# A change to a kernel

A Trainium2 kernel in Tile. Each change is traced through the code before it is run; then its result is given, and at the end why.

## The inputs

From the reference program:

~~~python
D_MODEL = 1024
BATCH = 1
SEQ = 128
DEPTH = 2
DEC_BATCH = 1
DEC_SEQ = 512
PAST_LEN = 128
GRID_W = 64
EPS = 1e-6
MLA_HEADS = 8
MLA_NOPE = 64
MLA_ROPE = 32
MLA_QK = MLA_NOPE + MLA_ROPE
MLA_V = 64
MLA_Q_RANK = 384
MLA_KV_RANK = 256
MLA_WIDTH = MLA_HEADS * MLA_V
ROPE_THETA = 10000.0
ATTN_BLOCK = 128
GDN_HEADS = 4
GDN_DK = 128
GDN_DV = 128
GDN_KW = GDN_HEADS * GDN_DK
GDN_VW = GDN_HEADS * GDN_DV
GDN_CHUNK = 64
CONV_W = 5
CM_GROUPS = 4
CM_CHUNK = 128
CM_WIDTH = 512
CM_GW = CM_WIDTH // CM_GROUPS
N_BRANCH = 3
BRANCH_W = 512
SPLIT_SIZES = (MLA_Q_RANK, MLA_KV_RANK, MLA_ROPE, MLA_WIDTH,
               2 * GDN_KW + GDN_VW, 2 * GDN_HEADS, 2 * GDN_HEADS, GDN_VW,
               CM_WIDTH, CM_WIDTH, CM_WIDTH, N_BRANCH * D_MODEL)
D_IN = sum(SPLIT_SIZES)
kernel_name = "hybrid_mla_gdn_chunkmlp_prefix_diffusion_step"
~~~

The reference program's inputs, by name, type and shape:

~~~text
x_prompt: float32 [1, 128, 1024]
x_sample: float32 [1, 512, 1024]
cache_ckv: float32 [1, 2, 128, 256]
cache_krope: float32 [1, 2, 128, 32]
state_gdn: float32 [1, 2, 2, 4, 128, 128]
c: float32 [1, 1024]
c_ctx: float32 [1024]
norm_g: float32 [2, 1024]
w_mod: float32 [2, 1024, 3072]
b_mod: float32 [2, 3072]
w_in: float32 [2, 1024, 7856]
q_a_norm: float32 [2, 384]
w_uq: float32 [2, 384, 768]
kv_a_norm: float32 [2, 256]
w_ukv: float32 [2, 256, 1024]
q_norm: float32 [2, 96]
k_norm: float32 [2, 96]
conv_w: float32 [2, 5, 1536]
a_log: float32 [2, 2, 4]
dt_bias: float32 [2, 2, 4]
gdn_onorm: float32 [2, 128]
cm_ln_g: float32 [2, 512]
cm_ln_b: float32 [2, 512]
w_s: float32 [2, 4, 128, 128]
b_s: float32 [2, 4, 128]
w_branch: float32 [2, 3, 512, 1024]
w_o: float32 [2, 1024, 1024]
~~~

## The kernel

This version passes the check below. Parts that the changes do not touch are left out, as marked.

~~~python
from contextlib import ExitStack
import concourse.bass as bass
import concourse.tile as tile
from concourse import mybir
from concourse._compat import with_exitstack
F32 = mybir.dt.float32
F32R = mybir.dt.float32r
I32 = mybir.dt.int32
AF = mybir.ActivationFunctionType
ALU = mybir.AluOpType
AX = mybir.AxisListType
PSUM = bass.MemoryType.PSUM
P = 128
NT = 640
NL = 512
HF = 320
KM = 8
DEPTH = 2
NB = {"G": 13, "V": 3, "qkv": 8, "C": 5, "D": 6, "ld": 1, "th": 3, "iv": 8, "Q": 8, "R": 12, "raw": 3, "hi": 3, "lo": 3}
EPS = 1e-6
HP = 100000
QK_SCALE = 96.0 ** -0.5
GELU_C = 0.7978845608028654
GELU_A = 0.044715
B_CQ, B_CKV, B_ZA, B_QKV, B_ZB, B_CU, B_CV, B_ZC, B_GL = 0, 3, 5, 9, 21, 25, 29, 33, 37
BLOCK_COLS = (
# ... lines 27 to 30 left out
    + [2736 + 128 * j for j in range(4)]
    + [3248 + 128 * j for j in range(4)]
    + [3760 + 128 * j for j in range(4)]
    + [4272 + 128 * j for j in range(4)]
    + [4784 + 128 * j for j in range(24)]
)
class Kern:
    pass
@with_exitstack
def trunk_kernel(ctx: ExitStack, tc: tile.TileContext, a, o, depth=DEPTH, dump=None):
    nc = tc.nc
    V, S, G, PE = nc.vector, nc.scalar, nc.gpsimd, nc.tensor
    const = ctx.enter_context(tc.tile_pool(name="const", bufs=1))
    lay = ctx.enter_context(tc.tile_pool(name="lay", bufs=2))
    sb = ctx.enter_context(tc.tile_pool(name="sb", bufs=2))
    ps = ctx.enter_context(tc.tile_pool(name="ps", bufs=2, space=PSUM))
    uid = [0]
    def T(shape, tag, dt=F32, bufs=None, pool=None):
        uid[0] += 1
        kw = {} if bufs is None else {"bufs": bufs}
        return (pool or sb).tile(shape, dt, tag=tag, name=f"{tag}_{uid[0]}", **kw)
    def pdense():
        return T([P, 512], "dn", pool=ps, bufs=2)
    def p1():
        return T([P, 512], "mm", pool=ps, bufs=2)
    def p2():
        return T([P, 1024], "p2", pool=ps, bufs=2)
    def X(tag, shape, dt=F32):
        return T(shape, tag, dt, bufs=NB[tag])
    def rsqrt(v, y, w):
        V.tensor_scalar(w.bitcast(I32), v.bitcast(I32), 1, None, ALU.logical_shift_right)
        V.tensor_scalar(y.bitcast(I32), w.bitcast(I32), -1.0, float(0x5F3759DF), ALU.mult, ALU.add)
        for _ in range(3):
            V.tensor_tensor(w, v, y, ALU.mult)
            V.scalar_tensor_tensor(w, w, -0.5, y, ALU.mult, ALU.mult)
            V.scalar_tensor_tensor(y, w, 1.5, y, ALU.add, ALU.mult)
        return y
    def R(shape):
        return X("R", shape)
    def dbg(name, t):
        if dump and name in dump:
            nc.sync.dma_start(dump[name], t)
    def cload(name, shape):
        t = T(shape, "c_" + name, pool=const)
        nc.sync.dma_start(t, a[name])
        return t
    cc = cload("cc", [P, KM, 2])
    ident = cload("ident", [P, P])
    dram = ctx.enter_context(tc.tile_pool(name="dram", bufs=1, space=bass.MemoryType.DRAM))
    xt = [None] * KM
    xsrc = [a["xT"][:, k, :] for k in range(KM)]
    masks = T([P, 2, P], "c_masks", pool=const)
    LE, GE = range(2)
    ones = T([P, P], "c_ones", pool=const)
    V.memset(ones, 1.0)
    strict = T([P, 2, P], "c_strict", F32R, pool=const)
    m01 = T([P, 2], "c_m01", pool=const)
    halves = T([P, 2], "c_halves", pool=const)
    i16 = T([P, 16], "c_i16", pool=const)
    msk16 = T([P, 32], "c_msk16", pool=const)
    cos = T([P, 6, 32], "c_cos", pool=const)
    sin = T([P, 6, 32], "c_sin", pool=const)
    ropeT = T([P, NT], "c_ropeT", pool=const)
    s32 = T([P, KM, 32], "c_s32", pool=const)
    V.memset(s32, 0.0)
    cth = T([P, KM, 2], "c_cth", pool=const)
    S.activation(cth, cc, AF.Tanh, scale=0.5)
    V.scalar_tensor_tensor(cth, cth, 1.0, cc, ALU.add, ALU.mult)
    V.tensor_scalar(s32[:, :, 0:2], cth, 0.5, None, ALU.mult)
    def wload(src):
        w = X("raw", [P, 512])
        nc.sync.dma_start(w[:, 0 : src.shape[1]], src)
        return w
    def split_w(w, hi, lo):
        S.copy(hi, w)
        V.tensor_tensor(lo, w, hi, ALU.subtract)
    def wsplit(src, m=P):
        n = src.shape[1]
        w, hi, lo = wload(src), X("hi", [P, 512], F32R), X("lo", [P, 512], F32R)
        with tc.high_priority(HP):
            split_w(w[:, 0:n], hi[:, 0:n], lo[:, 0:n])
        return [(hi[:, c : c + m], lo[:, c : c + m]) for c in range(0, n, m)]
    def mm3(out, ah, al, bh, bl, start, stop):
        PE.matmul(out, ah, bh, start=start, stop=False)
        PE.matmul(out, ah, bl, start=False, stop=False)
        PE.matmul(out, al, bh, start=False, stop=stop)
    def dense(wk, xh, xl, evac, m=P):
        for hf in range(2):
            acc = pdense()
            cs = slice(hf * HF, hf * HF + HF)
            for k, (wh, wl) in enumerate(wk):
                mm3(acc[0:m, 0:HF], wh, wl, xh[k][:, cs], xl[k][:, cs], k == 0, k == len(wk) - 1)
            with tc.high_priority(HP):
                evac(acc[0:m, 0:HF], hf * HF, hf * HF + HF)
    def dense_side(blocks):
        acc = []
        for n in range(len(blocks)):
            if n == 0:
                acc.append((pdense(), pdense()))
            else:
                p_ = p2()
                acc.append((p_[:, 0:512], p_[:, 512:1024]))
        def run(xh, xl):
            for k in range(KM):
                for (wk, m, evac), ac in zip(blocks, acc):
                    for hf in range(2):
                        cs = slice(hf * HF, hf * HF + HF)
                        mm3(ac[hf][0:m, 0:HF], wk[k][0], wk[k][1], xh[k][:, cs], xl[k][:, cs], k == 0, k == KM - 1)
            for (wk, m, evac), ac in zip(blocks, acc):
                with tc.high_priority(HP):
                    for hf in range(2):
                        evac(ac[hf][0:m, 0:HF], hf * HF, hf * HF + HF)
        return run
    class Mod:
        def __init__(self, l):
            self.l = l
            self.bm = T([P, 24], "bmod", pool=lay)
            nc.sync.dma_start(self.bm, a["b_mod"][l])
            self.ng = T([P, KM], "normg", pool=lay)
            nc.sync.dma_start(self.ng, a["norm_g"][l])
            self.raw = T([P, 24, 2], "mod", pool=lay)
            self.sc = T([P, KM, 2], "scale", pool=lay)
            self.gate = T([P, KM, 2], "gate", pool=lay)
        def groups(self, gs, psum=p2):
            acc = psum()
            for k in range(KM):
                if k and k % 2 == 0:
                    yield
                for i, g in enumerate(gs):
                    w = X("G", [P, 512])
                    nc.sync.dma_start(w, a["w_mod"][self.l, g, k])
                    for h in range(2):
                        q = 2 * i + h
                        PE.matmul(acc[32 * q : 32 * q + 32, 0:256], s32[:, k, :], w[:, 256 * h : 256 * h + 256], start=(k == 0), stop=(k == KM - 1), tile_position=(0, 32 * q))
            rows = T([P, 256], "mrow", bufs=1)
            V.tensor_copy(rows, acc[:, 0:256])
            pm = p1()
            for b in range(2):
                PE.transpose(pm[:, b * P : (b + 1) * P], rows[:, b * P : (b + 1) * P], ident)
            for i, g in enumerate(gs):
                tiles = slice(4 * g, 4 * g + 4)
                m = self.raw[:, tiles, :]
                bc = lambda v: v.unsqueeze(2).broadcast_to([P, 4, 2])
                bm = bc(self.bm[:, tiles]).rearrange("p (h b) c -> p h b c", b=2)
                src = pm[:, 0:256].rearrange("p (b i h c) -> p i h b c", b=2, i=2, h=2)[:, i, :, :, 0:2]
                V.tensor_tensor(m.rearrange("p (h b) c -> p h b c", b=2), src, bm, ALU.add)
                ks = slice(4 * (g % 2), 4 * (g % 2) + 4)
                if g // 2 == 1:
                    V.scalar_tensor_tensor(self.sc[:, ks, :], m, 1.0, bc(self.ng[:, ks]), ALU.add, ALU.mult)
                if g // 2 == 2:
                    V.tensor_scalar(self.gate[:, ks, :], m, 0.25, None, ALU.mult)
            yield
    STREAMS = ((0, NL, 0), (NL, NT, 1))
    def norm_add(k):
        if k == 0:
            nsum[0] = X("C", [P, NT])
        sq = nsum[0] if k == 0 else X("C", [P, NT])
        S.activation(sq, xt[k], AF.Square)
        if 0 < k < KM - 1:
            V.tensor_tensor(nsum[0], nsum[0], sq, ALU.add)
        return sq
    def norm_end(sq):
        pn = p2()
        for n, s_ in enumerate((nsum[0], sq)):
# ... lines 195 to 208 left out
    def make_h(rs, md, k):
        n = X("qkv", [P, NT])
        hi = T([P, NT], f"hh{k}", F32R, bufs=1)
        lo = T([P, NT], f"hl{k}", F32R, bufs=1)
        for c0, c1, s in STREAMS:
            cs, shift = slice(c0, c1), md.raw[:, k, s : s + 1]
            V.scalar_tensor_tensor(n[:, cs], xt[k][:, cs], md.sc[:, k, s : s + 1], rs[:, cs], ALU.mult, ALU.mult)
            S.activation(hi[:, cs], n[:, cs], AF.Identity, bias=shift)
            V.scalar_tensor_tensor(lo[:, cs], n[:, cs], shift, hi[:, cs], ALU.add, ALU.subtract)
        return hi, lo
    def tanh2(psrc, tag="th"):
        t = X("th", [P, HF])
        S.activation(t, psrc, AF.Tanh, scale=0.5)
        return t
    def split2(f):
        hi = X("qkv", [P, NT], F32R)
        S.copy(hi, f)
        lo = X("qkv", [P, NT], F32R)
        V.tensor_tensor(lo, f, hi, ALU.subtract)
        return hi, lo
    def spill(t):
        uid[0] += 1
        d_ = dram.tile([P, NT], F32, tag=f"sp{uid[0]}", name=f"sp{uid[0]}")
        nc.sync.dma_start(d_, t)
        return d_
    mods = []
    nsum = [None]
    def first_weights(l):
        return wsplit(a["w_small"][l], 48), wsplit(a["w_in"][l, B_QKV, 0]) + wsplit(a["w_in"][l, B_QKV, 1])
    def layer(l, md, hh, hl, fill, early):
        K = Kern()
        def lvec(name, shape, src=None):
            t = T(shape, "l_" + name, pool=lay)
            nc.sync.dma_start(t, a[name][l] if src is None else src)
            return t
        def win(b, evac):
            dense(wsplit(a["w_in"][l, b, 0]) + wsplit(a["w_in"][l, b, 1]), hh, hl, evac)
        convw = lvec("conv_w", [P, 12, 5])
        onorm = lvec("gdn_onorm", [P, 1])
        def conv_buf():
            buf = X("C", [P, NT + 8])
            G.memset(buf[:, 0:2], 0.0)
            G.memset(buf[:, 514:518], 0.0)
            G.memset(buf[:, 646:648], 0.0)
            def evac(acc, c0, c1):
                if c0 == 0:
                    S.copy(buf[:, 2:322], acc)
                else:
                    S.copy(buf[:, 322:514], acc[:, 0:192])
                    S.copy(buf[:, 518:646], acc[:, 192:320])
            return buf, evac
        def conv_silu(j, buf, outs):
            cv = X("C", [P, 644])
            S.activation(cv, buf[:, 0:644], AF.Copy, scale=convw[:, j, 0:1])
            for w in range(1, 5):
                V.scalar_tensor_tensor(cv, buf[:, w : w + 644], convw[:, j, w : w + 1], cv, ALU.mult, ALU.add)
            th = X("C", [P, 644])
            S.activation(th, cv, AF.Tanh, scale=0.5)
            V.scalar_tensor_tensor(outs[0], th[:, 0:512], 1.0, cv[:, 0:512], ALU.add, ALU.mult)
            V.scalar_tensor_tensor(outs[1], th[:, 516:644], 1.0, cv[:, 516:644], ALU.add, ALU.mult)
        smallT = X("C", [48, NT])
        begun, ev_q = conv_buf()
        ws, wq = early or first_weights(l)
        dense_side([(ws, 48, lambda acc, c0, c1: V.tensor_copy(smallT[:, c0:c1], acc)), (wq, P, ev_q)])(hh, hl)
        if l == 0:
            late_constants()
        pt = p1()
        for t in range(5):
            PE.transpose(pt[:, 48 * t : 48 * t + 48], smallT[:, t * P : (t + 1) * P], ident[0:48, 0:48])
        tok = T([P, 5, 48], "tok", bufs=1)
        V.tensor_copy(tok, pt[:, 0:240].rearrange("p (a b) -> p a b", b=48))
        nc.sync.dma_start(o["new_krope"][l], tok[:, 4, 0:32])
        alog = lvec("a_log", [P, 8], a["a_log"][l].partition_broadcast(P))
        dtb = lvec("dt_bias", [P, 8], a["dt_bias"][l].partition_broadcast(P))
        nea = T([P, 8], "nea", bufs=1)
        S.activation(nea, alog, AF.Exp)
        V.tensor_scalar(nea, nea, -1.0, None, ALU.mult)
        bc58 = lambda v: v.unsqueeze(1).broadcast_to([P, 5, 8])
        xa = T([P, 5, 8], "g_xa", bufs=1)
        V.tensor_tensor(xa, tok[:, :, 32:40], bc58(dtb), ALU.add)
        ya = T([P, 5, 8], "g_ya", bufs=1)
        S.activation(ya, xa, AF.Abs)
        S.activation(ya, ya, AF.Exp, scale=-1.0)
# ... lines 292 to 297 left out
        acc = T([P, 5, 8], "g_acc", bufs=1)
# ... lines 299 to 322 left out
        E = T([P, 5, 5, 8], "g_E", bufs=1)
# ... lines 324 to 329 left out
        def qkv_head(h, begun=()):
            out = []
            for n, j in enumerate((h, 4 + h, 8 + h)):
                t = X("qkv", [P, 5, P])
                if n < len(begun):
                    buf = begun[n]
                else:
                    buf, evac = conv_buf()
                    win(B_QKV + j, evac)
                conv_silu(j, buf, (t[:, 0:4, :], t[:, 4, :]))
                out.append(t)
            return out
        def gdn_head(h, qT, kT, vT):
# ... lines 343 to 395 left out
            Y = inverse(Bc, br2)
# ... lines 397 to 400 left out
                dbg(f"Yb{l}", Y[1])
            vn = [X("V", [P, 5, P]), X("V", [P, 5, P])]
            z = X("V", [P, 5, P])
            st = []
            for d in range(2):
                s0 = T([P, P], "Q", bufs=NB["Q"])
                nc.sync.dma_start(s0, a["state"][l, d, h])
                st.append(s0)
            zdone = [0] * 5
            def vnew(d, t, rp):
                pvn = p1()
                PE.matmul(pvn[:, 0:P], Y[d][:, t, :], rp, start=True, stop=True)
                vs = None
                if t != (3, 0)[d]:
                    vs = X("Q", [P, P])
                    S.activation(vs, pvn[:, 0:P], AF.Copy, scale=res[:, d, t : t + 1])
                S.activation(vn[d][:, t, :], pvn[:, 0:P], AF.Copy, scale=br2[:, d, t : t + 1])
                return vs
            def att_out(t, acc_z):
                po = p1()
                PE.matmul(po[:, 0:P], at[0][:, t, :], vn[0][:, t, :], start=True, stop=False)
                PE.matmul(po[:, 0:P], at[1][:, t, :], vn[1][:, t, :], start=False, stop=True)
                if acc_z:
                    V.tensor_tensor(z[:, t, :], po[:, 0:P], z[:, t, :], ALU.add)
                else:
                    V.tensor_copy(z[:, t, :], po[:, 0:P])
            for d in range(2):
                vs = vnew(d, 4, vt[:, 4, :])
                pc = p1()
                PE.matmul(pc[:, 0:P], kt_[:, 4, :], vs, start=True, stop=True)
                sc_ = T([P, P], "Q", bufs=NB["Q"])
                S.copy(sc_, pc[:, 0:P])
                nc.sync.dma_start(o["new_state"][l, d, h], sc_)
            att_out(4, False)
            for step in range(4):
                for d in range(2):
                    t = step if d == 0 else 3 - step
                    col = 4 * d + h
                    pks = p1()
                    PE.matmul(pks[:, 0:P], kT[:, t, :], st[d], start=True, stop=True)
                    PE.matmul(pks[:, P : 2 * P], qT[:, t, :], st[d], start=True, stop=True)
                    rp = T([P, P], "Q", bufs=NB["Q"])
                    V.scalar_tensor_tensor(rp, pks[:, 0:P], nE[:, d, t, col : col + 1], vt[:, t, :], ALU.mult, ALU.add)
# ... lines 444 to 480 left out
        def inverse(B, br2):
# ... lines 482 to 492 left out
            MIR = [16 * (j // 16) + 15 - j % 16 for j in range(32)]
# ... lines 494 to 509 left out
            LT = X("iv", [P, 5, 32])
# ... lines 511 to 535 left out
            Y = [X("G", [P, 5, P]), X("G", [P, 5, P])]
            for d in range(2):
                G.memset(Y[d], 0.0)
            YT = X("iv", [P, 5, 64])
# ... lines 540 to 593 left out
        def silu_block(b, tag):
            zt = X(tag, [P, NT])
            def evac(acc, c0, c1):
                th = tanh2(acc)
                V.scalar_tensor_tensor(zt[:, c0:c1], th, 1.0, acc, ALU.add, ALU.mult)
            win(b, evac)
            return zt
        def gelu_block(b, tag):
            gt_ = T([P, NT], tag, bufs=1)
            def evac(acc, c0, c1):
                q_ = X("th", [P, HF])
                S.activation(q_, acc, AF.Square)
                V.scalar_tensor_tensor(q_, q_, 1.0 / GELU_A, acc, ALU.add, ALU.mult)
                S.activation(q_, q_, AF.Tanh, scale=GELU_C * GELU_A)
                V.scalar_tensor_tensor(gt_[:, c0:c1], q_, 1.0, acc, ALU.add, ALU.mult)
            win(b, evac)
            return gt_
        heads = [qkv_head(0, [begun]), qkv_head(1)]
        gd = [gdn_head(0, *heads[0])]
        next(gd[0])
        gd.append(gdn_head(1, *heads[1]))
        next(gd[1])
        next(gd[0])
        next(gd[0], None)
        gv = [gelu_block(B_CV + q, f"ya{q}") for q in range(4)]
        heads.append(qkv_head(2))
        gd.append(gdn_head(2, *heads[2]))
        next(gd[2])
        next(gd[1])
        next(gd[1], None)
        with tc.high_priority(HP):
            vnt = []
            mv = T([P, 5, 2], "mv", bufs=1)
            for t in range(5):
                pt = pdense()
                for q in range(4):
                    PE.transpose(pt[:, q * P : (q + 1) * P], gv[q][:, t * P : (t + 1) * P], ident)
# ... lines 631 to 634 left out
                S.copy(vx, pt)
                vnt.append(vx)
            lv = R([P, 5])
            V.tensor_scalar(lv, mv[:, :, 1], 4.0 * EPS, None, ALU.add)
# ... lines 639 to 641 left out
        cu = [gelu_block(B_CU + q, f"ya{4 + q}") for q in range(4)]
        heads.append(qkv_head(3))
        gd.append(gdn_head(3, *heads[3]))
        next(gd[3])
        next(gd[2])
        next(gd[2], None)
        brC = []
        wsT = X("C", [P, 4, P])
        nc.sync.dma_start(wsT, a["w_sT"][l])
        bsb = X("C", [P, 512])
        nc.sync.dma_start(bsb, a["b_s"][l].partition_broadcast(P))
        lng = lvec("cm_ln_g", [P, 4])
        lnb = lvec("cm_ln_b", [P, 4])
        prs = pdense()
        PE.matmul(prs, ones, wsT.rearrange("p a b -> p (a b)"), start=True, stop=True)
        b2 = X("C", [P, 4, P])
        for q in range(4):
            V.scalar_tensor_tensor(b2[:, q, :], prs[:, q * P : (q + 1) * P], lnb[:, q : q + 1], bsb[:, q * P : (q + 1) * P], ALU.mult, ALU.add)
        lngh = T([P, 4], "lngh", bufs=1)
        V.tensor_scalar(b2, b2, 0.5, None, ALU.mult)
# ... lines 662 to 678 left out
        left = [0]
        def mod_fill():
            if fill:
                next(fill[0])
                left[0] = (left[0] + 1) % 4
                if left[0] == 0:
                    fill.pop(0)
        def branch(n, brs):
            bh, bl = [], []
            for q, f in enumerate(brs):
                if n == 0:
                    mod_fill()
                if n < 2:
                    u = X("ld", [P, NT])
                    nc.sync.dma_start(u, f)
                    f = silu_block((B_ZA, B_ZB)[n] + q, "C")
                    V.tensor_tensor(f, f, u, ALU.mult)
                hi, lo = split2(f)
                bh.append(hi)
                bl.append(lo)
            for m in range(KM):
                if n == 0:
                    mod_fill()
                ga = {}
                def ev1(acc, c0, c1):
                    ga[c0] = X("th", [P, HF])
                    S.activation(ga[c0], acc, AF.Tanh, scale=0.5)
# ... lines 706 to 710 left out
                def ev2(acc, c0, c1):
                    if first:
                        V.scalar_tensor_tensor(y[:, c0:c1], ga[c0], 1.0, acc, ALU.add, ALU.mult)
                    else:
                        V.scalar_tensor_tensor(ga[c0], ga[c0], 1.0, acc, ALU.add, ALU.mult)
                        V.tensor_tensor(y[:, c0:c1], y[:, c0:c1], ga[c0], ALU.add)
# ... lines 717 to 741 left out
                def evac(acc, c0, c1):
                    S.activation(hi[:, c0:c1], acc, AF.Copy, scale=norm[:, j : j + 1])
                    V.scalar_tensor_tensor(lo[:, c0:c1], acc, norm[:, j : j + 1], hi[:, c0:c1], ALU.mult, ALU.subtract)
                    S.activation(sq[:, c0:c1], acc, AF.Square)
                    if tag == "ckv" and c0:
                        S.copy(ckvc[:, j, :], acc[:, 192:320])
# ... lines 748 to 770 left out
        V.tensor_scalar(rkv2, rkv2, 1.0 / 96, None, ALU.mult)
        pt = p1()
        cks = T([P, 2, P], "iv", bufs=NB["iv"])
        for j in range(2):
            V.tensor_scalar(cks[:, j, :], ckvc[:, j, :], kva[:, j : j + 1], None, ALU.mult)
            PE.transpose(pt[:, j * P : (j + 1) * P], cks[:, j, :], ident)
        nck = T([P, 256], "iv", bufs=NB["iv"])
        V.tensor_scalar(nck, pt[:, 0:256], rkv[:, 4:5], None, ALU.mult)
        nc.sync.dma_start(o["new_ckv"][l], nck)
        cch = T([P, 2, P], "iv", bufs=NB["iv"])
        nc.sync.dma_start(cch, a["cache_ckvT"][l])
        cchh = T([P, 2, P], "iv", F32R, bufs=NB["iv"])
        cchl = T([P, 2, P], "iv", F32R, bufs=NB["iv"])
        for j in range(2):
            S.copy(cchh[:, j, :], cch[:, j, :])
            V.tensor_tensor(cchl[:, j, :], cch[:, j, :], cchh[:, j, :], ALU.subtract)
        krt = T([P, 6, 32], "krt", bufs=1)
        V.tensor_copy(krt[:, 0:5, :], tok[:, :, 0:32])
        nc.sync.dma_start(krt[:, 5, :], a["cache_krope"][l])
        ksq = T([P, 6, 32], "ksq", bufs=1)
        V.tensor_tensor(ksq, krt, krt, ALU.mult)
        ssr = T([P, 6], "ssr", bufs=1)
        V.tensor_reduce(ssr, ksq, AX.X, ALU.add)
        V.tensor_scalar(ssr, ssr, 1.0 / 96, EPS, ALU.mult, ALU.add)
        krot = T([P, 6, 32], "krot", bufs=1)
        kv4 = krt.rearrange("p t (a b c) -> p (t a) b c", a=2, b=2)
        ko4 = ksq.rearrange("p t (a b c) -> p (t a) b c", a=2, b=2)
        V.tensor_tensor(krot, krt, kcos, ALU.mult)
        s4 = ksin.rearrange("p t (a b c) -> p (t a) b c", a=2, b=2)
        V.tensor_tensor(ko4[:, :, 0, :], kv4[:, :, 1, :], s4[:, :, 0, :], ALU.mult)
        V.tensor_tensor(ko4[:, :, 1, :], kv4[:, :, 0, :], s4[:, :, 1, :], ALU.mult)
        V.tensor_tensor(krot, krot, ksq, ALU.add)
        brA = []
        def awsplit(src, n):
            w, hi, lo = X("G", [P, 576]), X("G", [P, 576], F32R), X("G", [P, 576], F32R)
            nc.sync.dma_start(w[:, 0:n], src)
            split_w(w[:, 0:n], hi[:, 0:n], lo[:, 0:n])
            return hi, lo
        class Pair:
            pass
        h2 = lambda p_: p_.rearrange("p (a b) -> p a b", b=512)[:, :, 0:HF]
        n2 = lambda t_: t_.rearrange("p (a b) -> p a b", b=HF)
        def prep(hp, pr):
            pr.qT = []
            ss = R([P, 2, 5])
            sq = [X("G", [P, NT]), X("G", [P, NT])]
            for j in range(2):
                wuh, wul = awsplit(a["w_uq"][l, 2 * hp + j], 384)
                pq = p2()
                for hf in range(2):
# ... lines 821 to 884 left out
            for j in range(2):
# ... lines 886 to 892 left out
                kT = X("G", [P, NT])
                S.copy(kT, ptk[:, 0:640])
                S.copy(pr.kTc[:, j, :], ptk[:, 640:768])
                pr.kT.append(kT)
            yield
        def softmax(src, n, pr, j, t, out):
            with tc.high_priority(HP):
                mx = T([P, 1], "mx1", bufs=3)
                V.tensor_reduce(mx, src, AX.X, ALU.max)
                sc_ = pr.scl[:, j, t : t + 1]
                V.scalar_tensor_tensor(mx, mx, -1.0, sc_, ALU.mult, ALU.mult)
                ls = T([P, 1], "ls1", bufs=3)
                S.activation(out, src, AF.Exp, scale=sc_, bias=mx[:, 0:1], accum_out=ls[:, 0:1])
                V.reciprocal(ls, ls)
                V.tensor_scalar(out, out, ls[:, 0:1], None, ALU.mult)
        def latent_tile(pr, qt):
            qs = slice(qt * P, (qt + 1) * P)
            PT = []
# ... lines 911 to 947 left out
        for _ in prep(0, pairs[0]):
            pass
        for hp in range(4):
# ... lines 951 to 963 left out
        for k in range(KM):
# ... lines 965 to 967 left out
            V.tensor_tensor(lo_, yacc[k], hi_, ALU.subtract)
            yh.append(hi_)
            yl.append(lo_)
        last = l == depth - 1
        for m in range(KM):
            wk = wsplit(a["w_o"][l, m, 0]) + wsplit(a["w_o"][l, m, 1])
            xo = X("ld", [P, NT])
            nc.sync.dma_start(xo, xsrc[m])
            xn = T([P, NT], f"ya{m}", bufs=1)
            def evac(acc, c0, c1):
                cuts = ((0, c1, 0),) if c0 == 0 else ((c0, NL, 0), (NL, c1, 1))
                for b0, b1, s in cuts:
                    V.scalar_tensor_tensor(xn[:, b0:b1], acc[:, b0 - c0 : b1 - c0], md.gate[:, m, s : s + 1], xo[:, b0:b1], ALU.mult, ALU.add)
            dense(wk, yh, yl, evac)
            if last:
                nc.sync.dma_start(o["y"][:, m, :], xn)
            else:
                xt[m] = xn
                xsrc[m] = spill(xn)
                sq = norm_add(m)
        return None if last else sq
    for k in range(KM):
        xt[k] = T([P, NT], f"ya{k}", bufs=1)
        nc.sync.dma_start(xt[k], a["xT"][:, k, :])
    mods.append(Mod(0))
    def mod_groups(l, gs):
        yield from mods[l].groups(gs)
    def late_constants():
        for name, t in (("masks", masks), ("m01", m01), ("halves", halves), ("i16", i16), ("msk16", msk16), ("cos", cos), ("sin", sin), ("ropeT", ropeT)):
            nc.sync.dma_start(t, a[name])
        sload = X("G", [P, 2, P])
        nc.sync.dma_start(sload, a["strict"])
        S.copy(strict, sload)
        mods.extend(Mod(l) for l in range(1, depth))
    for k in range(KM):
        sq = norm_add(k)
    hs = []
    for half in range(2):
        if half:
            early = first_weights(0)
        for n, _ in enumerate(mods[0].groups((half, 2 + half))):
            if half == 0 and n == 1:
                rs = norm_end(sq)
        hs += [make_h(rs, mods[0], k) for k in range(4 * half, 4 * half + 4)]
    for l in range(depth):
        fill = [] if l else [mod_groups(0, (4, 5))]
        if l + 1 < depth:
            fill += [mod_groups(l + 1, (g, 2 + g)) for g in range(2)]
        sq = layer(l, mods[l], [h[0] for h in hs], [h[1] for h in hs], fill, early if l == 0 else None)
        if l + 1 < depth:
            rs = norm_end(sq)
            for _ in mods[l + 1].groups((4, 5), p1):
                pass
            hs = [make_h(rs, mods[l + 1], k) for k in range(KM)]
def shape_constants(np):
    p = np.arange(128)
    f = lambda x: np.ascontiguousarray(x, dtype=np.float32)
    le = p[:, None] <= p[None, :]
    masks = np.stack([le, le.T], 1)
    strict = np.stack([p[:, None] > p[None, :], p[:, None] < p[None, :]], 1)
    low = (p % 32) < 16
    m01 = np.stack([low, ~low], 1)
    i16 = (p[:, None] % 16) == np.arange(16)[None, :]
    c32 = np.arange(32)
    msk16 = low[:, None] ^ (c32 < 16)[None, :]
    inv = np.float32(10000.0) ** (-np.arange(8, dtype=np.float32) / np.float32(8))
    tok = np.arange(512)
    ang = np.stack([(tok // 64).astype(np.float32)[:, None] * inv, (tok % 64).astype(np.float32)[:, None] * inv], 1)
    cs, sn = np.cos(ang), np.sin(ang)
    cos = np.stack([cs, cs], 2).reshape(4, 128, 32)
    sin = np.stack([-sn, sn], 2).reshape(4, 128, 32)
    ropeT = np.concatenate([np.ones((64, 640))] + [np.concatenate([t.reshape(512, 32).T, np.full((32, 128), v)], 1) for t, v in ((cos, 1.0), (sin, 0.0))], 0)
    cos = np.concatenate([cos, np.ones((2, 128, 32))], 0).transpose(1, 0, 2)
    sin = np.concatenate([sin, np.zeros((2, 128, 32))], 0).transpose(1, 0, 2)
    return {"ident": f(np.eye(128)), "masks": f(masks), "strict": f(strict), "m01": f(m01), "halves": f((p[:, None] < 64) == np.array([True, False])), "i16": f(i16), "msk16": f(msk16),
            "cos": f(cos), "sin": f(sin), "ropeT": f(ropeT)}
def lay_out(np, x):
    f = np.ascontiguousarray
    L = DEPTH
    A = {k: np.asarray(v) for k, v in x.items()}
# ... lines 1048 to 1082 left out
OUTS = {"y": (128, 8, 640), "new_ckv": (2, 128, 256), "new_krope": (2, 128, 32), "new_state": (2, 2, 4, 128, 128)}
def kernel(**inputs):
# ... lines 1085 to 1089 left out
    a = {k: nc.dram_tensor(f"in_{k}", v.shape, mybir.dt.from_np(v.dtype), kind="ExternalInput").ap() for k, v in arrays.items()}
    o = {k: nc.dram_tensor(f"out_{k}", s, F32, kind="ExternalOutput").ap() for k, s in OUTS.items()}
# ... lines 1092 to 1103 left out
~~~

## The check

Each version is built for the chip and then run in the instruction-level simulator with its race detector on. The run must end, and the outputs must be finite and agree with the reference within bounds. A version can fail by a data race, a semaphore race, a deadlock, NaN or inf, wrong values, a read of memory that it has not written, or a refusal by the build. The simulator fills memory that was never written with NaN and refuses most reads of bytes that still belong to an earlier tile. Tile gives a tile its slot at its first write; tiles of one tag take their slots in the order in which the code first writes them, while other ready work may be reordered; a deadlock over slots is found when the kernel is built.

## Change 1, to the kernel above

~~~diff
--- before.py
+++ after.py
@@ -34,12 +34,285 @@
     + [4272 + 128 * j for j in range(4)]
     + [4784 + 128 * j for j in range(24)]
 )
+ENG = {"V": "vector", "S": "scalar", "G": "gpsimd", "PE": "tensor", "SP": "sync"}
+TAIL = {"V": 80, "S": 95, "G": 60}
+HOP = {"V": 60, "S": 60, "G": 100, "PE": 60, "SP": 60}
+SLACK = 150
+ISSUE = 55
+DMA_LAG, DMA_RATE = 1900, 250.0
+class Op:
+    __slots__ = ("n", "eng", "meth", "args", "kw", "prio", "preds", "succs", "need", "tiles", "first", "ready", "occ", "lat", "end", "left", "ins", "ld")
+class Recorder:
+    def __init__(self, tc):
+        self.tc, self.ops, self.off = tc, [], 0
+        self.acc = {}
+        self.tag = {}
+        self.users = {}
+        self.boxes = {}
+        self.rows = {}
+    def engine(self, e):
+        return RecEngine(self, e)
+    def hp(self):
+        return RecHigh(self)
+    def tile(self, t, tag, psum, shape, bufs):
+        nm = t.tensor.name
+        self.tag[nm] = (tag, psum, bufs)
+        row = 1
+        for n in shape[1:]:
+            row *= n
+        self.rows[nm] = row
+        return t
+    def box(self, ap):
+        t = ap.tensor
+        key = (t.name, ap.offset, str(ap.ap))
+        b = self.boxes.get(key)
+        if b is None:
+            dims = [tuple(x) for x in ap.ap]
+            (ps, pc), free = dims[0], dims[1:]
+            row = self.rows[t.name]
+            p0, o = divmod(ap.offset, row)
+            offs = [o]
+            for st, ct in free:
+                if ct > 1 and st:
+                    offs = [x + st * i for x in offs for i in range(ct)]
+            m = 0
+            if self.tag[t.name][1]:
+                for x in {x // 512 for x in offs}:
+                    m |= 1 << x
+                b = (0, P, m)
+            else:
+                for x in offs:
+                    m |= 1 << x
+                b = (p0, p0 + (pc if ps else 1), m)
+            self.boxes[key] = b
+        return b
+    def add(self, eng, meth, args, kw):
+        op = Op()
+        op.n, op.eng, op.meth, op.args, op.kw = len(self.ops), eng, meth, args, kw
+        op.prio = op.n - self.off
+        op.preds, op.succs, op.tiles = set(), [], []
+        outs, ins = [], []
+        for i, x in enumerate(args):
+            if isinstance(x, bass.AP):
+                (outs if i == 0 else ins).append(x)
+        for k, x in kw.items():
+            if isinstance(x, bass.AP):
+                (outs if k == "accum_out" else ins).append(x)
+        for w, aps in ((False, ins), (True, outs)):
+            for ap in aps:
+                nm = ap.tensor.name
+                if nm not in self.tag:
+                    continue
+                p0, p1, m = self.box(ap)
+                lst = self.acc.setdefault(nm, [])
+                keep = []
+                for a_ in lst:
+                    q, qw, q0, q1, qm = a_
+                    hit = (w or qw) and q0 < p1 and p0 < q1 and (m & qm)
+                    if hit and not (eng == "PE" and q.eng == "PE" and w and qw) and q is not op:
+                        op.preds.add(q.n)
+                    if not (w and p0 <= q0 and q1 <= p1 and (qm & ~m) == 0 and q is not op and q.eng != "SP"):
+                        keep.append(a_)
+                keep.append((op, w, p0, p1, m))
+                self.acc[nm] = keep
+                u = self.users.setdefault(nm, [])
+                if not u or u[-1] is not op:
+                    u.append(op)
+                if nm not in op.tiles:
+                    op.tiles.append(nm)
+        self.cost(op, outs, ins)
+        self.ops.append(op)
+    def cost(self, op, outs, ins):
+        size = lambda x: x.free_size() if callable(x.free_size) else x.free_size
+        e = op.eng
+        op.ld = 0
+        if e == "SP":
+            big = max((x.nbytes() if callable(x.nbytes) else x.nbytes) for x in outs + ins)
+            op.occ, op.lat = ISSUE, big / DMA_RATE
+        elif e == "PE":
+            n = size(outs[0])
+            if op.meth == "transpose":
+                op.ld, op.occ = 107, max(n / 2.4, 64) + 2
+            elif ins[0].dtype == F32R:
+                op.ld, op.occ = 107, n / 2.4 + 13
+            else:
+                rows = ins[0].ap[0][1]
+                op.ld, op.occ = (107, 4 * n / 2.4 + 4) if rows > 64 else (40, 4 * n / 2.4 + 4)
+                if rows > 64:
+                    op.occ = max(op.occ, 120)
+            op.lat = op.occ + 180
+        else:
+            n = max(size(x) for x in outs[:1] + ins[:1])
+            ps = any(self.tag.get(x.tensor.name, ("", False, 0))[1] for x in outs + ins)
+            if e == "V":
+                quick = op.meth in ("tensor_scalar", "tensor_copy", "memset") and not ps
+                d = max(160, 150 + (0.63 if quick else 1.05 * (1 if not ps else 1.0)) * n)
+                if op.meth == "reciprocal":
+                    d = max(160, 150 + 2 * n)
+            elif e == "S":
+                d = max(230, 165 + 0.88 * n) + (190 if "accum_out" in op.kw else 0)
+            else:
+                d = 200 + 1.2 * n
+            op.occ, op.lat = d - TAIL[e], d
+    def plan(self):
+        import heapq
+        ops = self.ops
+        for op in ops:
+            for p in op.preds:
+                ops[p].succs.append(op)
+            op.left, op.ready, op.end = len(op.preds), 0.0, None
+            op.first = []
+        order, free, nxt, last = {}, {}, {}, {}
+        for nm, u in self.users.items():
+            tag, psum, bufs = self.tag[nm]
+            op0 = u[0]
+            op0.first.append(nm)
+            order.setdefault(tag, []).append((op0.n, nm))
+            free.setdefault(tag, [(0.0, None)] * bufs)
+            last[nm] = len(u)
+        pos = {}
+        for tag, l in order.items():
+            l.sort()
+            nxt[tag] = 0
+            for i, (_, nm) in enumerate(l):
+                pos[nm] = i
+        avail = {e: [] for e in ENG}
+        blocked = {}
+        busy = {e: 0.0 for e in ENG}
+        ev = []
+        seq = [0]
+        def post(t, kind, x):
+            seq[0] += 1
+            heapq.heappush(ev, (t, seq[0], kind, x))
+        pe = {"ld": 0.0, "mm": 0.0, "prev": 0.0}
+        dma_free = [0.0]
+        out = []
+        self.slotdeps = []
+        self.reads = {}
+        def slots_ok(op, t):
+            for nm in op.first:
+                tag = self.tag[nm][0]
+                if nxt[tag] != pos[nm] or not any(f[0] <= t for f in free[tag]):
+                    return tag
+            return None
+        def finish(op, start, t):
+            out.append(op)
+            for nm in op.first:
+                tag = self.tag[nm][0]
+                fl = free[tag]
+                i = min((i for i in range(len(fl)) if fl[i][0] <= t), key=lambda i: fl[i][0])
+                f = fl.pop(i)
+                if f[1] is not None:
+                    self.slotdeps.append((op, f[1]))
+                nxt[tag] += 1
+                for b in blocked.pop(tag, ()):
+                    post(t, "rdy", b)
+            for nm in op.tiles:
+                last[nm] -= 1
+                if last[nm] == 0:
+                    tag = self.tag[nm][0]
+                    te = max(x.end for x in self.users[nm]) + 60
+                    free[tag].append((te, nm))
+                    post(te, "slot", tag)
+            for s_ in op.succs:
+                s_.left -= 1
+                lag = 0.0
+                if s_.eng != op.eng or op.eng == "SP":
+                    lag = HOP[s_.eng] + (SLACK if s_.eng == "PE" else 0)
+                elif op.eng == "PE":
+                    lag = -180.0
+                s_.ready = max(s_.ready, op.end + lag)
+                if s_.left == 0:
+                    post(s_.ready, "rdy", s_)
+        def dispatch(e, t):
+            h = avail[e]
+            if busy[e] > t:
+                return
+            while h:
+                _, _, op = heapq.heappop(h)
+                tag = slots_ok(op, t)
+                if tag is not None:
+                    blocked.setdefault(tag, []).append(op)
+                    continue
+                if e == "PE":
+                    ld0 = max(pe["ld"], pe["prev"], t if op.ready > pe["prev"] else 0.0)
+                    ld1 = ld0 + op.ld
+                    mm0 = max(ld1, pe["mm"])
+                    pe["ld"], pe["prev"], pe["mm"] = ld1, mm0, mm0 + op.occ
+                    op.end = mm0 + op.lat
+                    busy[e] = mm0
+                elif e == "SP":
+                    s0 = max(t, dma_free[0])
+                    dma_free[0] = s0 + op.lat
+                    op.end = max(s0 + op.lat, t) + DMA_LAG
+                    busy[e] = t + op.occ
+                else:
+                    op.end = t + op.lat
+                    busy[e] = t + op.occ
+                finish(op, t, t)
+                post(busy[e], "eng", e)
+                return
+        for op in ops:
+            if op.left == 0:
+                post(0.0, "rdy", op)
+        while ev:
+            t = ev[0][0]
+            touched = set()
+            while ev and ev[0][0] <= t:
+                _, _, kind, x = heapq.heappop(ev)
+                if kind == "rdy":
+                    heapq.heappush(avail[x.eng], (x.prio, x.n, x))
+                    touched.add(x.eng)
+                elif kind == "eng":
+                    touched.add(x)
+                else:
+                    for b in blocked.pop(x, ()):
+                        heapq.heappush(avail[b.eng], (b.prio, b.n, b))
+                        touched.add(b.eng)
+            for e in touched:
+                dispatch(e, t)
+        assert len(out) == len(ops), (len(out), len(ops), {k: len(v) for k, v in blocked.items()})
+        self.total = max(op.end for op in out)
+        return out
+    def issue(self):
+        out = self.plan()
+        self.rank = {op.n: i for i, op in enumerate(out)}
+        nc = self.tc.nc
+        deps = {}
+        for op, nm in self.slotdeps:
+            deps.setdefault(op.n, []).append(nm)
+        no_sync = mybir.DependencyInfo(mybir.DependencyClass.NoSync, mybir.DependencyReason.DATA)
+        with self.tc.manual_schedule():
+            for op in out:
+                op.ins = getattr(getattr(nc, ENG[op.eng]), op.meth)(*op.args, **op.kw)
+        for op in out:
+            for nm in deps.get(op.n, ()):
+                lastof = {}
+                for u in self.users[nm]:
+                    if u.eng not in lastof or self.rank[u.n] > self.rank[lastof[u.eng].n]:
+                        lastof[u.eng] = u
+                for u in lastof.values():
+                    if u.eng != op.eng:
+                        pass
+class RecEngine:
+    def __init__(self, rec, e):
+        self.rec, self.e = rec, e
+    def __getattr__(self, meth):
+        return lambda *args, **kw: self.rec.add(self.e, meth, args, kw)
+class RecHigh:
+    def __init__(self, rec):
+        self.rec = rec
+    def __enter__(self):
+        self.rec.off += HP
+    def __exit__(self, *x):
+        self.rec.off -= HP
 class Kern:
     pass
 @with_exitstack
 def trunk_kernel(ctx: ExitStack, tc: tile.TileContext, a, o, depth=DEPTH, dump=None):
     nc = tc.nc
-    V, S, G, PE = nc.vector, nc.scalar, nc.gpsimd, nc.tensor
+    rec = Recorder(tc)
+    V, S, G, PE, SY = (rec.engine(e) for e in ("V", "S", "G", "PE", "SP"))
     const = ctx.enter_context(tc.tile_pool(name="const", bufs=1))
     lay = ctx.enter_context(tc.tile_pool(name="lay", bufs=2))
     sb = ctx.enter_context(tc.tile_pool(name="sb", bufs=2))
@@ -48,7 +321,8 @@
     def T(shape, tag, dt=F32, bufs=None, pool=None):
         uid[0] += 1
         kw = {} if bufs is None else {"bufs": bufs}
-        return (pool or sb).tile(shape, dt, tag=tag, name=f"{tag}_{uid[0]}", **kw)
+        t = (pool or sb).tile(shape, dt, tag=tag, name=f"{tag}_{uid[0]}", **kw)
+        return rec.tile(t, tag, pool is ps, shape, bufs or (2 if pool is lay or pool is None else 1))
     def pdense():
         return T([P, 512], "dn", pool=ps, bufs=2)
     def p1():
@@ -69,10 +343,10 @@
         return X("R", shape)
     def dbg(name, t):
         if dump and name in dump:
-            nc.sync.dma_start(dump[name], t)
+            SY.dma_start(dump[name], t)
     def cload(name, shape):
         t = T(shape, "c_" + name, pool=const)
-        nc.sync.dma_start(t, a[name])
+        SY.dma_start(t, a[name])
         return t
     cc = cload("cc", [P, KM, 2])
     ident = cload("ident", [P, P])
@@ -99,7 +373,7 @@
     V.tensor_scalar(s32[:, :, 0:2], cth, 0.5, None, ALU.mult)
     def wload(src):
         w = X("raw", [P, 512])
-        nc.sync.dma_start(w[:, 0 : src.shape[1]], src)
+        SY.dma_start(w[:, 0 : src.shape[1]], src)
         return w
     def split_w(w, hi, lo):
         S.copy(hi, w)
@@ -107,7 +381,7 @@
     def wsplit(src, m=P):
         n = src.shape[1]
         w, hi, lo = wload(src), X("hi", [P, 512], F32R), X("lo", [P, 512], F32R)
-        with tc.high_priority(HP):
+        with rec.hp():
             split_w(w[:, 0:n], hi[:, 0:n], lo[:, 0:n])
         return [(hi[:, c : c + m], lo[:, c : c + m]) for c in range(0, n, m)]
     def mm3(out, ah, al, bh, bl, start, stop):
@@ -120,7 +394,7 @@
             cs = slice(hf * HF, hf * HF + HF)
             for k, (wh, wl) in enumerate(wk):
                 mm3(acc[0:m, 0:HF], wh, wl, xh[k][:, cs], xl[k][:, cs], k == 0, k == len(wk) - 1)
-            with tc.high_priority(HP):
+            with rec.hp():
                 evac(acc[0:m, 0:HF], hf * HF, hf * HF + HF)
     def dense_side(blocks):
         acc = []
@@ -137,7 +411,7 @@
                         cs = slice(hf * HF, hf * HF + HF)
                         mm3(ac[hf][0:m, 0:HF], wk[k][0], wk[k][1], xh[k][:, cs], xl[k][:, cs], k == 0, k == KM - 1)
             for (wk, m, evac), ac in zip(blocks, acc):
-                with tc.high_priority(HP):
+                with rec.hp():
                     for hf in range(2):
                         evac(ac[hf][0:m, 0:HF], hf * HF, hf * HF + HF)
         return run
@@ -145,9 +419,9 @@
         def __init__(self, l):
             self.l = l
             self.bm = T([P, 24], "bmod", pool=lay)
-            nc.sync.dma_start(self.bm, a["b_mod"][l])
+            SY.dma_start(self.bm, a["b_mod"][l])
             self.ng = T([P, KM], "normg", pool=lay)
-            nc.sync.dma_start(self.ng, a["norm_g"][l])
+            SY.dma_start(self.ng, a["norm_g"][l])
             self.raw = T([P, 24, 2], "mod", pool=lay)
             self.sc = T([P, KM, 2], "scale", pool=lay)
             self.gate = T([P, KM, 2], "gate", pool=lay)
@@ -158,7 +432,7 @@
                     yield
                 for i, g in enumerate(gs):
                     w = X("G", [P, 512])
-                    nc.sync.dma_start(w, a["w_mod"][self.l, g, k])
+                    SY.dma_start(w, a["w_mod"][self.l, g, k])
                     for h in range(2):
                         q = 2 * i + h
                         PE.matmul(acc[32 * q : 32 * q + 32, 0:256], s32[:, k, :], w[:, 256 * h : 256 * h + 256], start=(k == 0), stop=(k == KM - 1), tile_position=(0, 32 * q))
@@ -229,7 +503,8 @@
     def spill(t):
         uid[0] += 1
         d_ = dram.tile([P, NT], F32, tag=f"sp{uid[0]}", name=f"sp{uid[0]}")
-        nc.sync.dma_start(d_, t)
+        rec.tile(d_, f"sp{uid[0]}", False, [P, NT], 1)
+        SY.dma_start(d_, t)
         return d_
     mods = []
     nsum = [None]
@@ -239,7 +514,7 @@
         K = Kern()
         def lvec(name, shape, src=None):
             t = T(shape, "l_" + name, pool=lay)
-            nc.sync.dma_start(t, a[name][l] if src is None else src)
+            SY.dma_start(t, a[name][l] if src is None else src)
             return t
         def win(b, evac):
             dense(wsplit(a["w_in"][l, b, 0]) + wsplit(a["w_in"][l, b, 1]), hh, hl, evac)
@@ -277,7 +552,7 @@
             PE.transpose(pt[:, 48 * t : 48 * t + 48], smallT[:, t * P : (t + 1) * P], ident[0:48, 0:48])
         tok = T([P, 5, 48], "tok", bufs=1)
         V.tensor_copy(tok, pt[:, 0:240].rearrange("p (a b) -> p a b", b=48))
-        nc.sync.dma_start(o["new_krope"][l], tok[:, 4, 0:32])
+        SY.dma_start(o["new_krope"][l], tok[:, 4, 0:32])
         alog = lvec("a_log", [P, 8], a["a_log"][l].partition_broadcast(P))
         dtb = lvec("dt_bias", [P, 8], a["dt_bias"][l].partition_broadcast(P))
         nea = T([P, 8], "nea", bufs=1)
@@ -404,7 +679,7 @@
             st = []
             for d in range(2):
                 s0 = T([P, P], "Q", bufs=NB["Q"])
-                nc.sync.dma_start(s0, a["state"][l, d, h])
+                SY.dma_start(s0, a["state"][l, d, h])
                 st.append(s0)
             zdone = [0] * 5
             def vnew(d, t, rp):
@@ -430,7 +705,7 @@
                 PE.matmul(pc[:, 0:P], kt_[:, 4, :], vs, start=True, stop=True)
                 sc_ = T([P, P], "Q", bufs=NB["Q"])
                 S.copy(sc_, pc[:, 0:P])
-                nc.sync.dma_start(o["new_state"][l, d, h], sc_)
+                SY.dma_start(o["new_state"][l, d, h], sc_)
             att_out(4, False)
             for step in range(4):
                 for d in range(2):
@@ -621,7 +896,7 @@
         next(gd[2])
         next(gd[1])
         next(gd[1], None)
-        with tc.high_priority(HP):
+        with rec.hp():
             vnt = []
             mv = T([P, 5, 2], "mv", bufs=1)
             for t in range(5):
@@ -647,9 +922,9 @@
         next(gd[2], None)
         brC = []
         wsT = X("C", [P, 4, P])
-        nc.sync.dma_start(wsT, a["w_sT"][l])
+        SY.dma_start(wsT, a["w_sT"][l])
         bsb = X("C", [P, 512])
-        nc.sync.dma_start(bsb, a["b_s"][l].partition_broadcast(P))
+        SY.dma_start(bsb, a["b_s"][l].partition_broadcast(P))
         lng = lvec("cm_ln_g", [P, 4])
         lnb = lvec("cm_ln_b", [P, 4])
         prs = pdense()
@@ -690,7 +965,7 @@
                     mod_fill()
                 if n < 2:
                     u = X("ld", [P, NT])
-                    nc.sync.dma_start(u, f)
+                    SY.dma_start(u, f)
                     f = silu_block((B_ZA, B_ZB)[n] + q, "C")
                     V.tensor_tensor(f, f, u, ALU.mult)
                 hi, lo = split2(f)
@@ -776,9 +1051,9 @@
             PE.transpose(pt[:, j * P : (j + 1) * P], cks[:, j, :], ident)
         nck = T([P, 256], "iv", bufs=NB["iv"])
         V.tensor_scalar(nck, pt[:, 0:256], rkv[:, 4:5], None, ALU.mult)
-        nc.sync.dma_start(o["new_ckv"][l], nck)
+        SY.dma_start(o["new_ckv"][l], nck)
         cch = T([P, 2, P], "iv", bufs=NB["iv"])
-        nc.sync.dma_start(cch, a["cache_ckvT"][l])
+        SY.dma_start(cch, a["cache_ckvT"][l])
         cchh = T([P, 2, P], "iv", F32R, bufs=NB["iv"])
         cchl = T([P, 2, P], "iv", F32R, bufs=NB["iv"])
         for j in range(2):
@@ -786,7 +1061,7 @@
             V.tensor_tensor(cchl[:, j, :], cch[:, j, :], cchh[:, j, :], ALU.subtract)
         krt = T([P, 6, 32], "krt", bufs=1)
         V.tensor_copy(krt[:, 0:5, :], tok[:, :, 0:32])
-        nc.sync.dma_start(krt[:, 5, :], a["cache_krope"][l])
+        SY.dma_start(krt[:, 5, :], a["cache_krope"][l])
         ksq = T([P, 6, 32], "ksq", bufs=1)
         V.tensor_tensor(ksq, krt, krt, ALU.mult)
         ssr = T([P, 6], "ssr", bufs=1)
@@ -803,7 +1078,7 @@
         brA = []
         def awsplit(src, n):
             w, hi, lo = X("G", [P, 576]), X("G", [P, 576], F32R), X("G", [P, 576], F32R)
-            nc.sync.dma_start(w[:, 0:n], src)
+            SY.dma_start(w[:, 0:n], src)
             split_w(w[:, 0:n], hi[:, 0:n], lo[:, 0:n])
             return hi, lo
         class Pair:
@@ -896,7 +1171,7 @@
                 pr.kT.append(kT)
             yield
         def softmax(src, n, pr, j, t, out):
-            with tc.high_priority(HP):
+            with rec.hp():
                 mx = T([P, 1], "mx1", bufs=3)
                 V.tensor_reduce(mx, src, AX.X, ALU.max)
                 sc_ = pr.scl[:, j, t : t + 1]
@@ -972,7 +1247,7 @@
         for m in range(KM):
             wk = wsplit(a["w_o"][l, m, 0]) + wsplit(a["w_o"][l, m, 1])
             xo = X("ld", [P, NT])
-            nc.sync.dma_start(xo, xsrc[m])
+            SY.dma_start(xo, xsrc[m])
             xn = T([P, NT], f"ya{m}", bufs=1)
             def evac(acc, c0, c1):
                 cuts = ((0, c1, 0),) if c0 == 0 else ((c0, NL, 0), (NL, c1, 1))
@@ -980,7 +1255,7 @@
                     V.scalar_tensor_tensor(xn[:, b0:b1], acc[:, b0 - c0 : b1 - c0], md.gate[:, m, s : s + 1], xo[:, b0:b1], ALU.mult, ALU.add)
             dense(wk, yh, yl, evac)
             if last:
-                nc.sync.dma_start(o["y"][:, m, :], xn)
+                SY.dma_start(o["y"][:, m, :], xn)
             else:
                 xt[m] = xn
                 xsrc[m] = spill(xn)
@@ -988,15 +1263,15 @@
         return None if last else sq
     for k in range(KM):
         xt[k] = T([P, NT], f"ya{k}", bufs=1)
-        nc.sync.dma_start(xt[k], a["xT"][:, k, :])
+        SY.dma_start(xt[k], a["xT"][:, k, :])
     mods.append(Mod(0))
     def mod_groups(l, gs):
         yield from mods[l].groups(gs)
     def late_constants():
         for name, t in (("masks", masks), ("m01", m01), ("halves", halves), ("i16", i16), ("msk16", msk16), ("cos", cos), ("sin", sin), ("ropeT", ropeT)):
-            nc.sync.dma_start(t, a[name])
+            SY.dma_start(t, a[name])
         sload = X("G", [P, 2, P])
-        nc.sync.dma_start(sload, a["strict"])
+        SY.dma_start(sload, a["strict"])
         S.copy(strict, sload)
         mods.extend(Mod(l) for l in range(1, depth))
     for k in range(KM):
@@ -1019,6 +1294,7 @@
             for _ in mods[l + 1].groups((4, 5), p1):
                 pass
             hs = [make_h(rs, mods[l + 1], k) for k in range(KM)]
+    rec.issue()
 def shape_constants(np):
     p = np.arange(128)
     f = lambda x: np.ascontiguousarray(x, dtype=np.float32)
~~~

### Trace

1. The diff, in order.
 - New `Op`, `Recorder`, `RecEngine`, `RecHigh`: every engine call is recorded, given `preds`, list-scheduled by `plan`, and emitted by `issue` under `tc.manual_schedule()`.
 - `V, S, G, PE, SY` become recording proxies.
 - `T` registers each tile with its tag, a PSUM flag and `bufs`.
 - All `nc.sync.dma_start` calls become `SY.dma_start`. `tc.high_priority(HP)` becomes `rec.hp()`, which lowers `prio` by 100000.
 - `spill` registers its DRAM tile. `rec.issue()` is called at the end.
 - No shape, bank count, tag or index of the kernel proper changes.

2. Registration. `bufs or (2 if pool is lay or pool is None else 1)` gives 2 for `lay` and `sb`, 1 for `const`. All PSUM calls pass `bufs=2`. These agree with the pools. `spill` registers tag `sp{n}` with 1, agreeing with the `dram` pool's `bufs=1`. This place closes.

3. Ordinary dependencies. Does a V read after an S write get an edge? `hit = (w or qw) and q0 < p1 and p0 < q1 and (m & qm)`; the reader adds `q.n`. For SBUF the mask is one bit per element of the row. `hi[:, cs]` written over 0:512 and read over 0:320 intersects. When a covering write drops an older entry, the pred to that entry has just been added, so order is kept transitively. DMA entries are kept. Input DRAM tensors are skipped, but they are only read. For non-PE pairs the edges hold.

4. PE against PE. The add is guarded by `not (eng == "PE" and q.eng == "PE" and w and qw)`. So two matmuls or transposes into one PSUM tile have no edge between them. PSUM boxes are `(0, P, m)`, bank masks with `x // 512`, so four transposes into one `[P, 512]` tile all have mask 1. Each later one covers the earlier, and the earlier entry is dropped from `acc`. An evacuation therefore has a pred only on the last recorded PE write. The question is whether the plan can still put a later write before the first one.

5. Slots in the plan. `op0 = u[0]; op0.first.append(nm)`: only the first recorded user of a tile carries the slot claim. `slots_ok` loops over `op.first`, so for every other user it returns None at once. In `dispatch`, a blocked op goes to `blocked` and `continue` pops the next one. Nothing then holds the tile's second write: it has no edge to the first (step 4) and no slot test. It is emitted while its tile has no slot in the plan.

6. The first matmul group on tag `dn` as a small trip. Layer 0, `dense_side`: `pdense()` twice gives the first two `dn` tiles, both slots free. The k=0 matmul with `start=True` claims its slot and goes first if its inputs are ready. Nothing goes wrong on this trip as far as slots are concerned. The danger lies where the claim is refused while other users are ready.

7. A middle trip where that is forced: the `vnt` loop. Recorded order: `gelu_block(B_CV + q)` for q = 0..3 (two `dn` tiles each), then `qkv_head(2)` (three `win`, six `dn` tiles), then `gdn_head` steps, then
 `for t in range(5): pt = pdense(); for q in range(4): PE.transpose(pt[:, q * P : ...], gv[q][:, t * P : ...], ident)`
 under `rec.hp()`. Call the five tiles T0..T4. For each, the first user is the q=0 transpose.
 - The q=0 transposes need `nxt[tag] == pos[nm]`. T0 stands behind the `dn` tiles of gelu q=2, q=3 and of `qkv_head(2)`, so these ops stay blocked until all of those have been started.
 - The q=1 transposes of T0..T4 have preds only on the DMA of `ident` and on the writes of `gv[1]`. Once `gelu_block` q=1 has been evacuated they are ready, with a priority about 100000 below that of any ordinary matmul. The PE pops them at once: T0 q1, T1 q1, T2 q1, T3 q1, T4 q1.
 - At that time gelu q=3's matmuls and the six `qkv_head(2)` halves are still to be issued: their weights pass through three `hi` and three `lo` slots, two of each per `win`, so they cannot all have been issued before `gv[1]` is complete.
 - Later the same happens for q=2, and for q=3 as its columns arrive. The q=0 ones come last.

8. What the builder makes of that order. `issue` emits `for op in out` under manual scheduling, so the PE stream carries first writes to five distinct `dn` tiles, T0 to T4, while `dn` has `bufs=2`. Tile gives a slot at the first write, which is now the q=1 transpose, not the q=0 one that the plan had in mind. At most two of the five can hold a slot. For T2 q1 to obtain one, another `dn` tile must be released, and T0 or T1 is released only after all its accessors. Those include its q=0, q=2 and q=3 transposes, which stand later on the same PE stream, behind T2 q1. They also include the bank copy `S.copy(vx, pt)`, which follows them in purpose.

9. Can another `dn` tile's release free the wait? Tiles already in use when T0 q1 appears can release two slots, which T0 and T1 take; T2 then needs a third. If an older tile still has a matmul to issue, it too stands behind on PE. The TensorE stream executes MATMULs in program order, the Trainium skill states; only LDWEIGHTS are pulled ahead. Under `tc.manual_schedule()` the PE order is the emitted one, so nothing behind T2 q1 can pass it. The circle is closed: T2 q1 waits for T0's release, and T0's release waits for T0 q0 behind T2 q1. Reading the manual order per engine or as one total order gives the same circle.

10. Is there some edge in `issue` that restores order? `deps` is built from `slotdeps`, but the inner body is `if u.eng != op.eng: pass`. `no_sync` is created and never used. Nothing is added.

11. Remaining places, briefly. `att_out` records `start=True` then `start=False` into `po`; if the first is refused a `mm` slot, the second may be emitted first, and on a chip the later `start=True` would discard its sum. An evacuation hanging only on the last PE write could likewise precede an earlier write. Both need a built kernel. `branch`, `gdn_head` and `inverse` are partly left out and are not needed.

12. Weighing. The slot circle over `dn` in the `vnt` loop follows from printed lines and is met at build; lost partial sums and early evacuations come only at run time. The forecast is a deadlock over PSUM slots, with wrong values as the alternative should the builder resolve slots otherwise.

Verdict before the run: it deadlocks (chance of passing: 7 in 100).

### Result

The version deadlocked.

~~~text
DeadlockException: Deadlock detected!
Tile C_195_263 (needed by I-4242, InstMemset from kernel.py::287) is waiting for a slot of tag 'C' of pool 'sb' (bufs=5); all of that tag's slots are held by C_116_184, C_147_215, C_159_227, C_171_239, C_183_251.
Tile krt_3136_3204 (needed by I-4296, InstDMACopy from kernel.py::287) is waiting for a slot of tag 'krt' of pool 'sb' (bufs=1); all of that tag's slots are held by krt_1064_1132.
If the tiles on a line above must be live at the same time, raise bufs= for their tag or give some of them another tag.
  line 1368, in kernel: with tile.TileContext(nc) as tc:
~~~

## Trying a fix

Step 5's fault: the untested second writers were memset I-4242 for C_195_263, with five C tiles holding bufs=5, and DMA I-4296 for krt_3136_3204 against krt_1064_1132. Every user must follow the first, claiming one; step 4's missing PE edges, behind step 11's losses, are restored too.

~~~diff
--- before.py
+++ after.py
@@ -110,5 +110,5 @@
                     q, qw, q0, q1, qm = a_
                     hit = (w or qw) and q0 < p1 and p0 < q1 and (m & qm)
-                    if hit and not (eng == "PE" and q.eng == "PE" and w and qw) and q is not op:
+                    if hit and q is not op:
                         op.preds.add(q.n)
                     if not (w and p0 <= q0 and q1 <= p1 and (qm & ~m) == 0 and q is not op and q.eng != "SP"):
@@ -119,4 +119,6 @@
                 if not u or u[-1] is not op:
                     u.append(op)
+                if u[0] is not op:
+                    op.preds.add(u[0].n)
                 if nm not in op.tiles:
                     op.tiles.append(nm)
~~~

Every user now follows the op that claims its tile's slot, so the emitted order should keep each tag within its bufs. PE writes to a bank keep their recorded order, so an evacuation follows all of them. All new edges point forward, so no cycle arises. The remaining risk is a recorded order that itself needs more than bufs tiles, which would trip plan's assert, or a left-out call whose operands the recorder misreads. Chance of passing: 77 in 100.

The patched version passed the check.

The pass confirms that holding every user behind its tile's first one, together with ordered PE writes, clears the deadlock; the patched version was not run on a chip. Neither hunk was tested alone, so the need for the PE hunk is unproven. The message does not say which memset of its tile I-4242 is. The DMA I-4296 is the firm case: the one printed DMA into a `krt` tile writes `krt[:, 5, :]` and is recorded after the `tensor_copy` that carries the claim. The patch cures the fault, with more order than needed: transposes into disjoint columns of one bank lose their freedom to swap, and a buffer's first recorded memset can no longer come after a disjoint later one. The recorder and its manual schedule stay.

## Why change 1 failed

A tile's slot claim sat on its first recorded user alone: `op0.first.append(nm)`, tested by `for nm in op.first`. A later user that overlaps no earlier access, or a PE write that overlaps only earlier PE writes, had neither an edge through that tile nor a slot test, so it could become the tile's first write in the emitted order, before the planned claim. Before change 1, Tile's own scheduler ordered the instructions and allocated the slots together, so no separate plan could disagree with it.

On a chip. The build stops while the instructions are being ordered, so no program exists and nothing reaches a chip.

The trace in hindsight. The trace foresaw the deadlock but placed it partly wrongly. Step 5 found the deciding rule; steps 6 to 9 followed it into PSUM tag `dn`. Step 12, "a deadlock over PSUM slots", is false: the message names `C` and `krt` of pool `sb`. Step 3, "For non-PE pairs the edges hold", covers only overlapping boxes: the disjoint memsets of `conv_buf` and the DMA into `krt[:, 5, :]` get no edge.

No run showed the `dn` circle, nor step 11's lost sums and early evacuations. The patched version rules those losses out, since `if hit and q is not op` orders the PE writes in a bank. Steps 4 and 10 hold.

To carry over. When a hand-made scheduler ties a tile's slot to its first recorded user, look for any later writer with no dependency on that first user (a memset of another edge, a DMA into another column, a write whose edge the recorder leaves out) that can be emitted first.
